# A change to a kernel

A Trainium2 kernel in Tile. Each change is traced through the code before it is run; then its result is given, and at the end why.

## The inputs

From the reference program:

~~~python
D_MODEL = 1024
BATCH = 1
SEQ = 4096
DEPTH = 1
DEC_BATCH = 1
DEC_SEQ = 32
PAST_LEN = 4096
CHUNK = 64
WINDOW = 128
D_MIX = D_MODEL
ATTN_WIDTH = D_MIX // 2
GLA_WIDTH = D_MIX - ATTN_WIDTH
HEAD_DIM = 64
N_HEADS = ATTN_WIDTH // HEAD_DIM
N_KV_HEADS = 2
GQA_GROUP = N_HEADS // N_KV_HEADS
ROT_DIM = HEAD_DIM // 4
ROPE_THETA = 500000.0
GLA_HEADS = 4
GLA_DV = GLA_WIDTH // GLA_HEADS
GLA_DK = GLA_DV // 2
GLA_RANK = 16
GATE_TAU = 16.0
NORM_EPS = 1e-6
IN_SIZES = (N_HEADS * HEAD_DIM, N_KV_HEADS * HEAD_DIM, N_KV_HEADS * HEAD_DIM, ATTN_WIDTH,
            GLA_HEADS * GLA_DK, GLA_HEADS * GLA_DK, GLA_WIDTH, GLA_WIDTH, GLA_RANK)
D_IN = sum(IN_SIZES)
kernel_name = 'hymba_swa_sink_gla_streaming_step'
_drawn_inputs = setup_inputs
def setup_inputs(seed: int = 0) -> dict:
    key = jax.random.key(seed)
    ks = jax.random.split(key, 13)
    nrm = jax.random.normal
    f32 = jnp.float32
    return {
        'x_prompt': nrm(ks[0], (BATCH, SEQ, D_MODEL), f32),
        'x_sample': nrm(ks[1], (DEC_BATCH, DEC_SEQ, D_MODEL), f32),
        'cache_k': nrm(ks[2], (DEPTH, DEC_BATCH, WINDOW, N_KV_HEADS, HEAD_DIM), f32),
        'cache_v': nrm(ks[3], (DEPTH, DEC_BATCH, WINDOW, N_KV_HEADS, HEAD_DIM), f32),
        'state_gla': 0.5 * nrm(ks[4], (DEPTH, DEC_BATCH, GLA_HEADS, GLA_DK, GLA_DV), f32),
        'norm_pre_w': 1.0 + 0.01 * nrm(ks[5], (DEPTH, D_MODEL), f32),
        'w_in': nrm(ks[6], (DEPTH, D_MODEL, D_IN), f32) * (D_MODEL ** -0.5),
        'attn_sinks': 0.5 * nrm(ks[7], (DEPTH, N_HEADS), f32),
        'w_gk_up': nrm(ks[8], (DEPTH, GLA_RANK, GLA_HEADS * GLA_DK), f32) * (GLA_RANK ** -0.5),
        'b_gk': 0.1 * nrm(ks[9], (DEPTH, GLA_HEADS * GLA_DK), f32),
        'gla_norm_w': 1.0 + 0.01 * nrm(ks[10], (DEPTH, GLA_DV), f32),
        'w_out': nrm(ks[11], (DEPTH, D_MIX, D_MODEL), f32) * (D_MIX ** -0.5),
        'norm_post_w': 1.0 + 0.01 * nrm(ks[12], (DEPTH, D_MODEL), f32),
    }
def setup_inputs(seed=0):
    import zlib
    import numpy as np
    out = dict(_drawn_inputs(seed))
    spreads = {}
    factors = {'norm_pre_w': 3.659,
     'attn_sinks': 64.0,
     'gla_norm_w': 38.265,
     'norm_post_w': 46.317,
     'cache_k': 8.0,
     'cache_v': 8.0,
     'state_gla': 3.75}
    for name, (base, spread) in spreads.items():
        noise = np.random.default_rng([zlib.crc32(name.encode()), seed]).standard_normal(out[name].shape)
        drawn = base * np.exp(spread * noise) if base else spread * noise
        out[name] = __import__('jax').numpy.asarray(drawn.astype(out[name].dtype))
    for name, factor in factors.items():
        out[name] = (out[name] * factor).astype(out[name].dtype)
    return out
~~~

## The kernel

This version passes the check below. Parts that the changes do not touch are left out, as marked.

~~~python
from contextlib import ExitStack
import concourse.bass as bass
import concourse.tile as tile
from concourse import mybir
from concourse.masks import make_identity
from concourse._compat import with_exitstack
F32 = mybir.dt.float32
BF16 = mybir.dt.bfloat16
U8 = mybir.dt.uint8
F32R = mybir.dt.float32r
I32 = mybir.dt.int32
AF = mybir.ActivationFunctionType
ALU = mybir.AluOpType
AX = mybir.AxisListType
PSUM = bass.MemoryType.PSUM
DRAM = bass.MemoryType.DRAM
P = 128
D = 1024
KC = D // P
SEQ = 4096
# ... lines 21 to 27 stand in the diff
@with_exitstack
def hybrid_kernel(
    ctx: ExitStack,
    tc: tile.TileContext,
    x: bass.AP,
    xT: bass.AP,
    w_in: bass.AP,
    w_out: bass.AP,
    npre: bass.AP,
    npost: bass.AP,
    gnw: bass.AP,
    bgk: bass.AP,
    wup: bass.AP,
    sinks: bass.AP,
    ckT: bass.AP,
    cv: bass.AP,
    state: bass.AP,
# ... lines 45 to 51 stand in the diff
    nsp: bass.AP,
    nks: bass.AP,
    nvs: bass.AP,
    nss: bass.AP,
):
    nc = tc.nc
    T = SEQ + NS
    NBLK = SEQ // TB
    LAST = NBLK - 1
    SB = NBLK // 2
    XB = TB + NS
    wp = ctx.enter_context(tc.tile_pool(name="wp", bufs=1))
    cp = ctx.enter_context(tc.tile_pool(name="cp", bufs=1))
    xp = ctx.enter_context(tc.tile_pool(name="xp", bufs=6))
    sp = ctx.enter_context(tc.tile_pool(name="sp", bufs=3))
    wk = ctx.enter_context(tc.tile_pool(name="wk", bufs=1))
    dp = ctx.enter_context(tc.tile_pool(name="dp", bufs=1, space=DRAM))
    pm = ctx.enter_context(tc.tile_pool(name="pm", bufs=4, space=PSUM))
    pc = ctx.enter_context(tc.tile_pool(name="pc", bufs=4, space=PSUM))
    mixg_d = dp.tile([512, T], F32, name="mixg_d")
    mixa_d = dp.tile([512, T], F32, name="mixa_d")
    rs_d = dp.tile([T, 1], F32, name="rs_d")
    BUFS = {"A": (2048, 6), "B": (2048, 6), "C": (2048, 6), "D": (2048, 6), "E": (4096, 3), "F": (1024, 10)}
    def tl(tag, shape, name, dt=F32):
        n = 2 if dt == BF16 else 4
        for d_ in shape[1:]:
            n *= d_
        assert n <= BUFS[tag][0], (name, n)
        return wk.tile(shape, dt, name=name, tag=tag, bufs=BUFS[tag][1])
    def mm_bank(name):
        return pm.tile([P, 512], F32, name=name, tag="mm")
    def ch_bank(name):
        return pc.tile([P, 512], F32, name=name, tag="ch")
    nc.scalar.preload_act_table_set("natural_log_exp_and_others")
    npre_sb = cp.tile([P, KC], F32, name="npre_sb")
    nc.sync.dma_start(npre_sb, npre)
    def rsqrt_mean(out, ssum, n, width, tag):
        rows, n_ = ssum.shape
        w_ = sp.tile([P, 4, width], F32, name=f"w_{tag}", tag=f"rw{width}", bufs=2)
        v, l, r0, q = [w_[:rows, j, :n_] for j in range(4)]
        nc.vector.tensor_scalar(v, ssum, 1.0 / n, EPS, op0=ALU.mult, op1=ALU.add)
        nc.scalar.activation(l, v, AF.Ln)
        nc.scalar.activation(r0, l, AF.Exp, scale=-0.5)
        nc.vector.tensor_tensor(q, r0, r0, op=ALU.mult)
        nc.vector.tensor_tensor(q, q, v, op=ALU.mult)
        nc.vector.tensor_scalar(q, q, -0.5, 1.5, op0=ALU.mult, op1=ALU.add)
        nc.vector.tensor_tensor(out, r0, q, op=ALU.mult)
    def split(hi, lo, src, eng=None):
        nc.scalar.activation(hi, src, AF.Copy)
        (eng or nc.vector).tensor_tensor(lo, src, hi.bitcast(F32), op=ALU.subtract)
    def split_w(hi, lo, st, scale):
        nc.scalar.activation(hi, st, AF.Copy, scale=scale)
        nc.vector.scalar_tensor_tensor(lo, st, scale, hi.bitcast(F32), op0=ALU.mult, op1=ALU.subtract)
    def stage():
        return xp.tile([P, 2 * XB], F32, name="xst", tag="xst", bufs=3)
    def wa_tiles(pre):
        return [[wp.tile([P, 512], F32R, name=f"{pre}a{k}{s}", tag=f"wa{k}{s}") for s in "hl"] for k in range(KC)]
    def wb_tiles(pre):
        return [[wp.tile([P, 768], F32R, name=f"{pre}b{k}{s}", tag=f"wb{k}{s}") for s in "hl"] for k in range(KC)]
    def load_x(blk, pre, srcs):
        nt = XB if (blk == SB and pre != "o") else TB
        t0 = blk * TB
        hs, ls = [], []
        for h in range(KC // 2):
            st = stage()[:, : 2 * nt].rearrange("p (c t) -> p c t", t=nt)
            src = srcs[h // 2][h % 2 * 2 * P : (h % 2 * 2 + 2) * P].rearrange("(c p) t -> p c t", p=P)
            nc.sync.dma_start(st[:, :, :TB], src[:, :, t0 : t0 + TB])
            if nt == XB:
                nc.sync.dma_start(st[:, :, TB:], src[:, :, SEQ:T])
            hi = xp.tile([P, 2, XB], F32R, name=f"{pre}xh", tag="xh")
            lo = xp.tile([P, 2, XB], F32R, name=f"{pre}xl", tag="xl")
            split(hi[:, :, :nt], lo[:, :, :nt], st, nc.gpsimd)
# ... lines 124 to 126 left out
    def stack_tile(pre):
        t_ = tl("E", [P, KC, P], f"{pre}stk", F32R)
        nc.gpsimd.memset(t_.bitcast(F32), 0.0)
        return t_
    def stack_sample(pre, hs, ls):
        t_ = stack_tile(pre)
        for k in range(KC):
            nc.gpsimd.tensor_copy(t_[:, k, 0:NS], hs[k][:, TB:XB].bitcast(F32))
            nc.gpsimd.tensor_copy(t_[:, k, NS : 2 * NS], ls[k][:, TB:XB].bitcast(F32))
        return t_
    def load_stack(pre, srcs):
        t_ = stack_tile(pre)
        for h in range(2):
            st = stage()[:, : 4 * NS].rearrange("p (c t) -> p c t", t=NS)
            nc.sync.dma_start(st, srcs[h][:, SEQ:T].rearrange("(c p) t -> p c t", p=P))
# ... lines 142 to 151 left out
    def proj_N(pss, w_of, passes_of):
        for k in range(KC):
            passes = passes_of(k)
            cols = 0
            for i, (a, hl) in enumerate(passes):
                for g, ps in enumerate(pss):
                    nc.tensor.matmul(ps, a, w_of(k, hl, g), start=(k == 0 and i == 0),
                                     stop=(k == KC - 1 and i == len(passes) - 1))
                    cols += ps.shape[1]
            yield cols / 2.4
    def tile_passes(hs, ls, t):
        ts_ = slice(t * P, t * P + P)
        return lambda k: ((hs[k][:, ts_], 0), (hs[k][:, ts_], 1), (ls[k][:, ts_], 0))
    def stack_passes(stk):
        return lambda k: ((stk[:, k], 0), (stk[:, k], 1))
    def unstack(outs):
        zs = []
        for o_ in outs:
            wd = o_.shape[1]
# ... lines 171 to 178 left out
    G = {}
    def gla_consts():
        ident = cp.tile([P, P], F32, name="ident")
# ... lines 182 to 204 left out
        for t_ in gts + bd + sbd:
            nc.gpsimd.memset(t_.bitcast(F32), 0.0)
        for t_ in ats:
# ... lines 208 to 212 left out
        G.update(ident=ident, gnw=gnw_sb, bgk=bgk_sb, msk=msk, rst=rst, wu=wu, gts=gts, ats=ats, bd=bd, sbd=sbd, p=Sp, s=Ss, nb=0, nt=0)
# ... lines 214 to 219 left out
        G.update(wa=wa)
    def gla_weights_b():
        wb = wb_tiles("g")
        wc = [wp.tile([P, KC, 272], F32R, name=f"gc{s}", tag=f"wc{s}") for s in "hl"]
# ... lines 224 to 233 left out
        G.update(wb=wb, wc=wc)
    def load_gla(blk):
# ... lines 236 to 238 left out
        for key, t0, n in [("p", blk * TB, TB)] + ([("s", SEQ, NS)] if blk == SB else []):
            ntl, pt = max(1, n // P), min(n, P)
# ... lines 241 to 249 left out
            R = xp.tile([P, min(n, TB)], F32, name="R" + key, tag="R" + key, bufs=1)
# ... lines 251 to 255 left out
    def gla_proj(blk, loaded):
        hs, ls, rss = loaded
        last = blk == SB
        wa, wb, wc = G["wa"], G["wb"], G["wc"]
        keys = [("p", blk * TB, TB)] + ([("s", SEQ, NS)] if last else [])
        cs = []
        for (key, t0, n), (rs, R) in zip(keys, rss):
# ... lines 263 to 273 left out
        for j, nm in ((0, "q"), (1, "k")):
            sc = 0.125 if j == 0 else 1.0
            ps = None
            for c2 in range(2):
                cc = (2 * j + c2) * P
                w_of = lambda k: (wa[k][0][:, cc : cc + P], wa[k][1][:, cc : cc + P])
                if last:
                    ps = mm_bank("psb")
# ... lines 282 to 285 left out
                        nc.vector.scalar_tensor_tensor(qk_tile(c, nm)[:, c2, :n], ps[:, off : off + n], sc, c["R"][:, :n], op0=ALU.mult, op1=ALU.mult)
                        off += n
                else:
                    ps = mm_bank("psb") if ps is None else ps
# ... lines 290 to 298 left out
    def gla_proj_s(blk, loaded):
# ... lines 300 to 302 left out
    def gla_proj_n(c, passes_of):
        wb, wc = G["wb"], G["wc"]
        if True:
            pt = min(c["n"], P)
            c["gl"] = []
            for i in range(max(1, c["n"] // P)):
                pss = [mm_bank("psn") for _ in range(3)]
# ... lines 310 to 333 left out
    def gla_chain(c):
        key, t0, n, qf, kf = c["key"], c["t0"], c["n"], c["q"], c["k"]
        ident, bgk_sb = G["ident"], G["bgk"]
        ntl, pt = max(1, n // P), min(n, P)
# ... lines 338 to 355 left out
        nc.scalar.activation(ta, ta, AF.Exp, scale=-1.0)
        nc.scalar.activation(ta, ta, AF.Ln, bias=1.0)
# ... lines 358 to 370 left out
        nc.scalar.activation(tb, ta, AF.Exp, scale=1.0 / 16)
        nc.scalar.activation(ta, ta, AF.Exp, scale=-1.0 / 16)
        nc.scalar.activation(fm, cm, AF.Exp, scale=1.0 / 16)
# ... lines 374 to 385 left out
        def scores(i):
            tw = slice(i * P, i * P + P)
            at = G["ats"][G["nt"] % 2]
            G["nt"] += 1
            for d_, s_ in zip(bd, (qh, ql)):
                for e_ in range(2):
                    r_ = slice(64 * e_, 64 * e_ + 64)
# ... lines 393 to 401 left out
            kn = tl("F", [P, 256], "kn")
# ... lines 403 to 406 left out
        def outputs(i, at, kn):
            tw = slice(i * P, i * P + P)
# ... lines 409 to 411 left out
            for e_ in range(2):
                r_ = slice(64 * e_, 64 * e_ + 64)
                split(sbd[0][r_, :, e_, :], sbd[1][r_, :, e_, :], Sm[r_])
            pu = ch_bank("pu")[:, :256].rearrange("p (a e) -> p a e", a=2)
            for h in range(4):
                p_, b_ = h // 2, 64 * (h % 2)
                nc.tensor.matmul(pu[b_ : b_ + 64, p_, :], kn[:, h * 64 : (h + 1) * 64], vf[:, h * P : (h + 1) * P], start=True, stop=True)
            Sn = tl("F", [P, 2, P], "Sn")
            nc.vector.tensor_tensor(Sn, pu, Sm, op=ALU.add)
            nc.vector.tensor_tensor(Sn, Sn, el[:, :, i].unsqueeze(2).to_broadcast([P, 2, P]), op=ALU.mult)
            G[key] = Sn
            po = ch_bank("po")
            for p_ in range(2):
                for e_ in range(2):
                    h = 2 * p_ + e_
                    nc.tensor.matmul(po[:, h * P : (h + 1) * P], at[:, h, :], vf[:, h * P : (h + 1) * P], start=(e_ == 0), stop=False)
                for n_, (a_, b_) in enumerate(((qh, sbd[0]), (qh, sbd[1]), (ql, sbd[0]))):
                    nc.tensor.matmul(po[:, 256 * p_ : 256 * p_ + 256], a_[:, p_, tw], b_[:, p_], start=False, stop=(n_ == 2))
            og = tl("A", [P, 512], "og")[:pt]
            nc.scalar.activation(og, po[:pt], AF.Square)
            s4 = sp.tile([P, 4], F32, name="s4", tag="s4", bufs=2)[:pt]
            nc.vector.tensor_reduce(s4, og.rearrange("p (h e) -> p h e", h=4), axis=AX.X, op=ALU.add)
            rh = sp.tile([P, 4], F32, name="rh", tag="rh", bufs=2)[:pt]
            rsqrt_mean(rh, s4, P, 4, "h")
            for h in range(4):
                hs_ = slice(h * P, (h + 1) * P)
                nc.vector.scalar_tensor_tensor(og[:, hs_], po[:pt, hs_], rh[:, h : h + 1], sg[:, hs_], op0=ALU.mult, op1=ALU.mult)
            return og
        mx = tl("E", [P, 4, TB], "mxg")
        def mixT(i, og):
            px = ch_bank("px").rearrange("p (h t) -> p h t", t=P)
            for h in range(4):
                nc.tensor.transpose(px[:, h, :pt], og[:, h * P : (h + 1) * P], ident[:pt, :pt])
            nc.scalar.copy(mx[:, :, i * P : i * P + pt], px[:, :, :pt])
        yield 13000
        a0 = scores(0)
        yield 2500
        if ntl == 2:
            a1 = scores(1)
            yield 1300
        o0 = outputs(0, *a0)
        yield 2600
        if ntl == 2:
            o1 = outputs(1, *a1)
        yield 2600
        mixT(0, o0)
        yield 2600
        if ntl == 2:
            mixT(1, o1)
        nc.sync.dma_start(mixg_d[:, t0 : t0 + n].rearrange("(c p) t -> p c t", p=P), mx[:, :, :n])
        if key == "s":
            nc.sync.dma_start(nss, G["s"])
        elif c["blk"] == LAST:
            nc.sync.dma_start(nsp, G["p"])
    A = {}
    shuf = [(i + 8) % 16 if i < 16 else i for i in range(32)]
    def attn_weights_a():
        wa = wa_tiles("a")
        for k in range(KC):
            st = stage()[:, :512]
            nc.sync.dma_start(st, w_in[k * P : (k + 1) * P, 768:1280])
            split_w(wa[k][0], wa[k][1], st, npre_sb[:, k : k + 1])
        A.update(wa=wa)
    def attn_weights_b():
        wb = wb_tiles("a")
        for k in range(KC):
            for a_, b_ in ((512, 768), (0, 512)):
# ... lines 479 to 493 stand in the diff
            h0 = kb[64 * g : 64 * g + 64, g, 0, off : off + n]
            oth = 64 - 64 * g
            nc.scalar.activation(h0, src, AF.Copy)
# ... lines 497 to 507 stand in the diff
        hs, ls = loaded
        last = blk == SB
        t0 = blk * TB
        wa, wb = A["wa"], A["wb"]
        cs = [dict(key="p", t0=t0, n=TB, off=0, blk=blk, q=[])]
        if last:
            cs.append(dict(key="s", t0=SEQ, n=NS, off=TB, blk=blk, q=[]))
        for c in cs:
            n = c["n"]
            smp = c["key"] == "s"
            small = lambda nm, w_: sp.tile([P, w_], F32, name=nm, tag="s" + nm, bufs=1) if smp else tl("F", [P, TB], nm)
            c["R"], c["RC"], c["RS"] = [small(nm, NS)[:, :n] for nm in ("Ra", "RC", "RS")]
            row_scale(c["t0"], n, c["R"])
            nc.sync.dma_start(c["RC"], cosT[:, c["t0"] : c["t0"] + n])
            nc.sync.dma_start(c["RS"], sinT[:, c["t0"] : c["t0"] + n])
            nc.gpsimd.tensor_tensor(c["RC"], c["RC"], c["R"], op=ALU.mult)
            nc.gpsimd.tensor_tensor(c["RS"], c["RS"], c["R"], op=ALU.mult)
            c["sg"] = small("sg", 4 * NS).rearrange("p (c t) -> p c t", t=NS) if smp else tl("E", [P, 4, TB], "sgT")
        def rot(src, c):
            m, n = src.shape[1], c["n"]
            if n < P:
                raw, sw = [sp.tile([P, 1, NS], F32, name=nm + "s", tag=nm + "s", bufs=2) for nm in ("raw", "sw")]
            else:
                raw, sw = [tl("C", [P, 2, TB], nm)[:, :m, :n] for nm in ("raw", "sw")]
            nc.scalar.copy(raw, src)
            nc.vector.stream_shuffle(sw, raw, shuf)
            nc.gpsimd.tensor_tensor(sw, sw, c["RS"].unsqueeze(1).to_broadcast([P, m, n]), op=ALU.mult)
            nc.vector.tensor_tensor(raw, raw, c["RC"].unsqueeze(1).to_broadcast([P, m, n]), op=ALU.mult)
            nc.vector.tensor_tensor(raw, raw, sw, op=ALU.add)
            return raw
        def use_k(src, c):
            n = c["n"]
            kr = rot(src, c)[:, 0]
            c["kr"] = kr
            kb = wp.tile([P, 2, 2, P + TB], F32R, name="kb", tag="wch" if blk % 2 == (0 if c["key"] == "p" else 1) else "wcl")
            if c["key"] == "s":
# ... lines 544 to 575 stand in the diff
                m, n = src.shape[1], c["n"]
                jj = j
                xa = c["sg"][:, jj : jj + m, :n]
                nc.vector.tensor_tensor(xa, src, c["R"].unsqueeze(1).to_broadcast([P, m, n]), op=ALU.mult)
                e = sp.tile([P, 1, NS], F32, name="eas", tag="raws", bufs=2) if n < P else tl("C", [P, 2, TB], "ea")[:, :m, :n]
                nc.scalar.activation(e, xa, AF.Exp, scale=-1.0)
                nc.scalar.activation(e, e, AF.Ln, bias=1.0)
                nc.scalar.activation(e, e, AF.Exp, scale=-1.0)
                nc.gpsimd.tensor_tensor(xa, xa, e, op=ALU.mult)
            return use
        kvs = [(wb, 512, use_k), (wb, 640, use_v)]
        qs = [(wb, j * P, use_q) for j in range(4)]
        gs = [(wa, j * P, use_g(j)) for j in range(4)]
        pairs = [gs[:2], gs[2:], kvs, qs[:2], qs[2:]] if blk == 0 else [kvs, gs[:2], gs[2:], qs[:2], qs[2:]]
        for pair in pairs:
            if last:
                for w, cc, use in pair:
                    ps = mm_bank("psa")
                    yield from proj_T(ps[:, :XB], lambda k: (w[k][0][:, cc : cc + P], w[k][1][:, cc : cc + P]), hs, ls, XB)
                    for c in cs:
                        use(ps[:, c["off"] : c["off"] + c["n"]].unsqueeze(1), c)
            else:
                ps = mm_bank("psa").rearrange("p (c t) -> p c t", t=TB)
                for j, (w, cc, use) in enumerate(pair):
                    yield from proj_T(ps[:, j], lambda k: (w[k][0][:, cc : cc + P], w[k][1][:, cc : cc + P]), hs, ls, TB)
                if pair is kvs:
                    use_k(ps[:, 0:1], cs[0])
                    use_v(ps[:, 1:2], cs[0])
                else:
                    pair[0][2](ps, cs[0])
# ... lines 606 to 703 stand in the diff
        def store():
            nc.sync.dma_start(mixa_d[:, t0 : t0 + n].rearrange("(c p) t -> p c t", p=P), sgT[:, :, :n])
        units = [(i, g) for i in range(ntl) for g in range(2)]
        return [(scores, transp, values, i, g, store if (i, g) == units[-1] else None, vtransp if g == 0 else None) for i, g in units]
    pipe = []
    def attn_chain(c):
        U = 26400 / 22.5
        first = True
        for unit in (attn_units(c) if c is not None else [None, None]):
            if first and c is not None:
                yield 2 * U
            if unit is not None and unit[6] is not None:
                unit[6](unit[3])
            if unit is not None:
                pipe.append([unit, unit[0](unit[3], unit[4])])
            yield (1 if first and c is not None else 2) * U
            first = False
            if len(pipe) > (2 if unit is not None else 0) and len(pipe[0]) == 3:
                (_, _, val, i, g, store, _), _, pts = pipe.pop(0)
                val(i, g, pts)
                if store is not None:
                    store()
            yield U
            if len(pipe) > (1 if unit is not None else 0) and len(pipe[0 if unit is None else -2]) == 2:
                q = pipe[0 if unit is None else -2]
                q.append(q[0][1](q[0][3], q[0][4], q[1]))
            yield 2 * U
    O = {}
    def out_weights(half):
        if half == 0:
            ones_c = cp.tile([P, 1], F32, name="ones_c")
            nc.vector.memset(ones_c, 1.0)
            O.update(ones=ones_c, w=[None, None])
        O["w"][half] = (wa_tiles, wb_tiles)[half]("o")
        if True:
            for k in range(KC):
                st = stage()[:, :512]
                nc.sync.dma_start(st, w_out[k * P : (k + 1) * P, 512 * half : 512 * half + 512])
                d_ = O["w"][half][k]
                split_w(d_[0][:, :512], d_[1][:, :512], st, G["gnw"] if k >= 4 else O["ones"])
        if half == 1:
            npw = wp.tile([P, D], F32, name="npw", tag="wch")
            nc.sync.dma_start(npw, npost.to_broadcast([P, D]))
            O.update(npw=npw)
    def load_out(blk):
        if blk == NBLK:
            return load_stack("o", (mixa_d, mixg_d))
        return load_x(blk, "o", (mixa_d, mixg_d))
    def out_proj(blk, loaded):
        w, npw = O["w"], O["npw"]
        early = {}
        if blk == 0:
            for i in range(2):
                early[i] = [mm_bank("pso") for _ in range(2)]
                yield from proj_N(early[i][:1], lambda k, hl, g_: w[0][k][hl][:, :512], tile_passes(loaded[0], loaded[1], i))
        smp = blk == NBLK
        pt = NS if smp else P
        for i in range(1 if smp else 2):
            r0 = blk * TB + i * P
            xn = tl("E", [P, D], "xo")[:pt]
            nc.sync.dma_start(xn, x[r0 : r0 + pt])
            pss = early[i] if early else [mm_bank("pso") for _ in range(2)]
            passes = stack_passes(loaded) if smp else tile_passes(loaded[0], loaded[1], i)
            for g in (1,) if early else (0, 1):
                yield from proj_N([pss[g]], lambda k, hl, g_: w[g][k][hl][:, :512], passes)
            if smp:
                pss = unstack(pss)
            s2 = sp.tile([P, 2], F32, name="s2", tag="s2", bufs=2)[:pt]
            yt = [tl("A", [P, 512], "yt")[:pt] for g in range(2)]
            for g in range(2):
                nc.scalar.activation(yt[g], pss[g][:pt], AF.Square, accum_out=s2[:, g : g + 1])
            sm = sp.tile([P, 1], F32, name="sm", tag="sm", bufs=2)[:pt]
            nc.vector.tensor_tensor(sm, s2[:, 0:1], s2[:, 1:2], op=ALU.add)
            rp = sp.tile([P, 1], F32, name="rp", tag="rp", bufs=2)[:pt]
            rsqrt_mean(rp, sm, D, 1, "p")
            for g in range(2):
                gs = slice(512 * g, 512 * g + 512)
                nc.vector.scalar_tensor_tensor(yt[g], pss[g][:pt], rp, npw[:pt, gs], op0=ALU.mult, op1=ALU.mult)
                nc.gpsimd.tensor_tensor(yt[g], yt[g], xn[:, gs], op=ALU.add)
                nc.sync.dma_start(y[r0 : r0 + pt, gs], yt[g])
        return []
    phases = []
    for b in range(NBLK):
        phases.append((load_gla, gla_proj, gla_chain, b))
        if b == SB:
            phases.append((None, gla_proj_s, gla_chain, None))
    for b in range(NBLK):
        phases.append((load_attn, attn_proj, attn_chain, b))
    for b in range(NBLK // 2):
        phases.append((load_out, out_proj, None, b))
    phases.append((load_out, out_proj, None, NBLK))
    for b in range(NBLK // 2, NBLK):
        phases.append((load_out, out_proj, None, b))
    def chains(before, fn, cs, flush):
        yield from before or ()
        for c in cs:
            yield from fn(c)
        if flush:
            yield from fn(None)
    with tc.manual_schedule(engines={mybir.EngineType.PE}):
        nxt = load_gla(0)
        gla_weights_a()
        gla_consts()
        gla_weights_b()
        chain = None
        for s_, (ld, pj, ch, b) in enumerate(phases):
            cur = nxt
            if (pj, b) == (gla_proj, LAST):
                attn_weights_a()
                attn_consts()
            if (pj, b) == (attn_proj, 0):
                attn_weights_b()
            if (pj, b) == (attn_proj, LAST):
                out_weights(0)
            if (pj, b) == (out_proj, 0):
                out_weights(1)
            if pj is not gla_proj_s:
                later = [p for p in phases[s_ + 1 :] if p[0] is not None]
                nxt = later[0][0](later[0][3]) if later else None
            box = []
            def filler():
                box.append((yield from pj(b, cur)))
            fl = filler()
            credit = 0.0
            while chain is not None and not box:
                want = next(chain, None)
                if want is None:
                    chain = None
                    break
                credit -= want
                while credit < 0 and not box:
                    credit += next(fl, 0.0)
            for _ in fl:
                pass
            if ch is not None:
                if chain is not None and pj is not gla_proj_s:
                    for _ in chain:
                        pass
                    chain = None
                chain = chains(chain, ch, box[0], (pj, b) == (attn_proj, LAST))
        for _ in chain or ():
            pass
def _consts(np):
    T = SEQ + NS
    e = (-np.arange(8, dtype=np.float32) * np.float32(2.0 / 16)).astype(np.float64)
    inv = (500000.0 ** e).astype(np.float32)
    ang = (np.arange(T).astype(np.float32)[:, None] * inv[None, :]).astype(np.float64)
    cos, sin = np.cos(ang).astype(np.float32), np.sin(ang).astype(np.float32)
    cosT = np.ones((P, T), np.float32)
    sinT = np.zeros((P, T), np.float32)
    for h in range(2):
        b = 64 * h
        cosT[b : b + 8] = cos.T
        cosT[b + 8 : b + 16] = cos.T
        sinT[b : b + 8] = -sin.T
# ... lines 859 to 877 stand in the diff
        "w_in": g["w_in"][0],
        "w_out": g["w_out"][0],
        "npre": g["norm_pre_w"][0].reshape(KC, P).T,
        "npost": g["norm_post_w"],
# ... lines 882 to 895 stand in the diff
        "y": (SEQ + NS, D),
        "nkp": (P, P),
        "nvp": (P, P),
        "nsp": (P, 2, P),
        "nks": (NS, P),
        "nvs": (NS, P),
        "nss": (P, 2, P),
    }
    nc = _bacc.Bacc("TRN2", target_bir_lowering=False, num_devices=1)
    args = [nc.dram_tensor(k, a.shape, mybir.dt.from_np(a.dtype), kind="ExternalInput").ap() for k, a in arrs.items()]
    args += [nc.dram_tensor("out_" + k, s, F32, kind="ExternalOutput").ap() for k, s in outs.items()]
# ... lines 907 to 909 left out
    o = {k: np.asarray(r["out_" + k]) for k in outs}
    st = lambda a: a.transpose(1, 0, 2).reshape(1, 1, 4, 64, P)
    return (
        o["y"][None, :SEQ],
        o["y"][None, SEQ:],
        o["nkp"].reshape(1, 1, P, 2, 64),
        o["nvp"].reshape(1, 1, P, 2, 64),
        st(o["nsp"]),
        o["nks"].reshape(1, 1, NS, 2, 64),
        o["nvs"].reshape(1, 1, NS, 2, 64),
        st(o["nss"]),
    )
~~~

## The check

Each version is built for the chip and then run in the instruction-level simulator with its race detector on. The run must end, and the outputs must be finite and agree with the reference within bounds. A version can fail by a data race, a semaphore race, a deadlock, NaN or inf, wrong values, a read of memory that it has not written, or a refusal by the build. The simulator fills memory that was never written with NaN and refuses most reads of bytes that still belong to an earlier tile. Tile gives a tile its slot at its first write; tiles of one tag take their slots in the order in which the code first writes them, while other ready work may be reordered; a deadlock over slots is found when the kernel is built.

## Change 1, to the kernel above

~~~diff
--- before.py
+++ after.py
@@ -21,7 +21,6 @@
 NS = 32
 TB = 256
 EPS = 1e-6
-NEG = -1e30
 NA = 1280
 NG = 1552
 NN = 1040
@@ -45,7 +44,6 @@
     cosT: bass.AP,
     sinT: bass.AP,
     causal: bass.AP,
-    wmask: bass.AP,
     y: bass.AP,
     nkp: bass.AP,
     nvp: bass.AP,
@@ -479,15 +477,12 @@
                 st = stage()[:, : b_ - a_]
                 nc.sync.dma_start(st, w_in[k * P : (k + 1) * P, a_:b_])
                 split_w(wb[k][0][:, a_:b_], wb[k][1][:, a_:b_], st, npre_sb[:, k : k + 1])
-        A.update(wb=wb, kb=None, v=None)
+        A.update(wb=wb, kb=None, v=(None, None))
     def attn_consts():
-        sk = cp.tile([P, 8], F32, name="sk")
-        nc.sync.dma_start(sk, sinks.to_broadcast([P, 8]))
-        sk8 = cp.tile([P, 8], F32, name="sk8")
-        nc.vector.tensor_scalar(sk8, sk, 8.0, None, op0=ALU.mult)
-        wm = cp.tile([P, 256], F32, name="wm")
-        nc.sync.dma_start(wm, wmask[0])
-        A.update(sk=sk, sk8=sk8, wm=wm)
+        sk = cp.tile([P, 4], F32, name="sk")
+        for e_ in range(2):
+            nc.sync.dma_start(sk[64 * e_ : 64 * e_ + 64], sinks[:, e_ * 4 : e_ * 4 + 4].to_broadcast([64, 4]))
+        A.update(sk=sk)
     def kv_split(kf, kb, off, n):
         for g in range(2):
             src = kf[64 * g : 64 * g + 64, :n]
@@ -497,11 +492,6 @@
             nc.scalar.activation(kb[oth : oth + 64, g, 0, off : off + n], src, AF.Copy)
             nc.vector.tensor_tensor(kb[64 * g : 64 * g + 64, g, 1, off : off + n], src, h0.bitcast(F32), op=ALU.subtract)
             nc.vector.tensor_tensor(kb[oth : oth + 64, g, 1, off : off + n], src, h0.bitcast(F32), op=ALU.subtract)
-    def v_split(vn, rows):
-        v2 = tl("F", [P, 2, 2, 64], "v2", F32R)
-        vv = vn.rearrange("p (g d) -> p g d", g=2)
-        split(v2[:rows, :, 0, :], v2[:rows, :, 1, :], vv)
-        return v2
     def load_attn(blk):
         return load_x(blk, "a", (xT[0:512], xT[512:1024]))
     def attn_proj(blk, loaded):
@@ -544,32 +534,35 @@
                 kc = tl("F", [P, P], "kc")
                 nc.sync.dma_start(kc, ckT)
                 kv_split(kc, kb, 0, P)
-            elif blk == 0:
-                nc.gpsimd.memset(kb[:, :, :, 0:P].bitcast(F32), 0.0)
-            else:
+            elif blk > 0:
                 nc.gpsimd.tensor_copy(kb[:, :, :, 0:P], A["kb"][:, :, :, TB : TB + P].bitcast(F32))
             if c["key"] == "p":
                 A["kb"] = kb
             kv_split(kr, kb, P, n)
             c["kb"] = kb
         def use_v(src, c):
-            c["vT"] = (sp.tile([P, NS], F32, name="vTs", tag="vTs", bufs=1) if c["key"] == "s" else tl("F", [P, TB], "vT"))[:, : c["n"]]
-            nc.vector.tensor_tensor(c["vT"], src[:, 0], c["R"], op=ALU.mult)
+            n = c["n"]
+            c["vT"] = sp.tile([P, 64], F32, name="vTs", tag="vTs", bufs=1) if n < P else tl("F", [P, TB], "vT")
+            if n < P:
+                nc.gpsimd.memset(c["vT"], 0.0)
+            nc.vector.tensor_tensor(c["vT"][:, :n], src[:, 0], c["R"], op=ALU.mult)
         def use_q(src, c):
             n = c["n"]
             qr = rot(src, c)
             for b in range(qr.shape[1]):
                 if n < P:
                     if not c["q"]:
-                        c["qall"] = tl("E", [P, 4, 2, P], "q2s", F32R)
+                        c["qall"] = tl("D", [P, 4, 1, 2, 64], "q2s", F32R)
                         nc.gpsimd.memset(c["qall"].bitcast(F32), 0.0)
                     q2 = c["qall"][:, len(c["q"])]
                 else:
-                    q2 = tl("D", [P, 2, TB], "q2", F32R)
+                    q2 = tl("D", [P, 4, 2, 64], "q2", F32R)
+                tw = min(n, 64)
                 for e_ in range(2):
                     r_, o_ = slice(64 * e_, 64 * e_ + 64), slice(64 - 64 * e_, 128 - 64 * e_)
-                    nc.scalar.activation(q2[r_, e_, :n], qr[r_, b], AF.Copy)
-                    nc.vector.tensor_tensor(q2[o_, e_, :n], qr[r_, b], q2[r_, e_, :n].bitcast(F32), op=ALU.subtract)
+                    qv = qr[r_, b].rearrange("p (s t) -> p s t", t=tw)
+                    nc.scalar.activation(q2[r_, :, e_, :tw], qv, AF.Copy)
+                    nc.vector.tensor_tensor(q2[o_, :, e_, :tw], qv, q2[r_, :, e_, :tw].bitcast(F32), op=ALU.subtract)
                 c["q"].append(q2)
         def use_g(j):
             def use(src, c):
@@ -606,98 +599,130 @@
         return cs
     def attn_units(c):
         key, t0, n, blk, kb, sgT = c["key"], c["t0"], c["n"], c["blk"], c["kb"], c["sg"]
-        ident, sk, sk8 = G["ident"], A["sk"], A["sk8"]
-        ntl, pt = max(1, n // P), min(n, P)
-        if key == "s":
+        ident, sk = G["ident"], A["sk"]
+        smp = key == "s"
+        ntl, nu, pt = max(1, n // P), min(2, (n + 63) // 64), min(n, P)
+        if smp:
             cvt = tl("F", [P, P], "cvt")
             nc.sync.dma_start(cvt, cv)
-            vs = [v_split(cvt, P)]
-        elif blk == 0:
-            v2 = tl("F", [P, 2, 2, 64], "v2", F32R)
-            nc.gpsimd.memset(v2.bitcast(F32), 0.0)
-            vs = [v2]
-            wm1 = tl("F", [P, 256], "wm1")
-            nc.sync.dma_start(wm1, wmask[1])
+            vp = tl("F", [P, 2, 2, 64], "v2", F32R)
+            vv = cvt.rearrange("p (g d) -> p g d", g=2)
+            split(vp[:, :, 0, :], vp[:, :, 1, :], vv)
+            vs = [(vp, None)]
         else:
             vs = [A["v"]]
         def vtransp(i):
-            pv = ch_bank("pvt")
-            nc.tensor.transpose(pv[:pt, :P], c["vT"][:, i * P : i * P + pt], ident)
-            fin = key == "s" or (blk == LAST and i == ntl - 1)
+            pv = ch_bank("pvt").rearrange("p (s c) -> p s c", c=P)
+            v2, vd = tl("F", [P, 2, 2, 64], "v2", F32R), tl("B", [P, 2, 2, 2, 64], "vd", F32R)
+            if not smp:
+                nc.tensor.transpose(pv[:, 0], c["vT"][:, i * P : i * P + P], ident)
+            for s_ in range(nu):
+                o_ = i * P + 64 * s_
+                nc.tensor.transpose(pv[:, 1 + s_], c["vT"][:, o_ : o_ + 64].unsqueeze(1).to_broadcast([P, 2, 64]), ident)
+            fin = smp or (blk == LAST and i == ntl - 1)
             if fin:
-                nc.tensor.transpose(pv[:pt, P : 2 * P], c["kr"][:, i * P : i * P + pt], ident)
-            vn = tl("F", [P, 2 * P], "vn")[:pt]
-            wd = 2 * P if fin else P
-            nc.scalar.copy(vn[:, :wd], pv[:pt, :wd])
-            if fin:
-                nc.sync.dma_start(nvp if key == "p" else nvs, vn[:, :P])
-                nc.sync.dma_start(nkp if key == "p" else nks, vn[:, P:])
-            vs.append(v_split(vn[:, :P], pt))
-            if key == "p":
+                nc.tensor.transpose(pv[:pt, 3], c["kr"][:, i * P : i * P + pt], ident)
+                vn = tl("F", [P, 2 * P], "vn")[:pt]
+                nc.scalar.copy(vn[:, :P], pv[:pt, 1 if smp else 0])
+                nc.scalar.copy(vn[:, P:], pv[:pt, 3])
+                nc.sync.dma_start(nvs if smp else nvp, vn[:, :P])
+                nc.sync.dma_start(nks if smp else nkp, vn[:, P:])
+            pvg = pv.rearrange("p s (g d) -> p s g d", g=2)
+            if not smp:
+                split(v2[:, :, 0, :], v2[:, :, 1, :], pvg[:, 0])
+            split(vd[:, :nu, :, 0, :], vd[:, :nu, :, 1, :], pvg[:, 1 : 1 + nu])
+            vs.append((v2, vd))
+            if not smp:
                 A["v"] = vs[-1]
-        nk = P + pt
+        def parts(i, u):
+            o_ = i * P
+            if not smp and blk == 0 and i == 0:
+                return (o_ + P, 64, None, 0) if u == 0 else (o_ + P, P, 0, None)
+            if u == 0:
+                return (o_, P + min(pt, 64), 0, P)
+            return (o_ + 64, P + 64, 64, 0)
         def scores(i, g):
-            wm = wm1 if (blk == 0 and i == 0) else A["wm"]
-            mx = sp.tile([P, 4], F32, name="mx", tag="mx")[:pt]
-            ll = sp.tile([P, 4], F32, name="ll", tag="ll")[:pt]
+            mx = sp.tile([P, 2, 2], F32, name="mx", tag="mx")
+            ll = sp.tile([P, 2, 2], F32, name="ll", tag="ll")
             pps = []
-            for b in range(2):
-                ps = ch_bank("pss").rearrange("p (c k) -> p c k", c=2)
-                pp = tl("A", [P, 2, 256], "pp")
-                for e_ in range(2):
-                    a_ = c["q"][2 * g + b][:, e_, i * P : i * P + P]
-                    nc.tensor.matmul(ps[:, e_, :nk], a_, kb[:, g, 0, i * P : i * P + nk], start=True, stop=False)
-                    nc.tensor.matmul(ps[:, e_, :nk], a_, kb[:, g, 1, i * P : i * P + nk], start=False, stop=True)
-                for e_ in range(2):
-                    hl = 2 * b + e_
-                    nc.vector.tensor_tensor_reduce(pp[:pt, e_, :nk], ps[:pt, e_, :nk], wm[:pt, :nk], 1.0, sk8[:pt, 4 * g + hl : 4 * g + hl + 1],
-                                                   op0=ALU.add, op1=ALU.max, accum_out=mx[:, hl : hl + 1])
+            pss = []
+            for u in range(nu):
+                ps = ch_bank("pss")[:, :384].rearrange("p (b k) -> p b k", b=2)
+                k0, nk, _, _ = parts(i, u)
+                for b in range(2):
+                    a_ = c["q"][2 * g + b][:, 2 * i + u].rearrange("p e t -> p (e t)")
+                    for hl in range(2):
+                        nc.tensor.matmul(ps[:, b, :nk], a_, kb[:, g, hl, k0 : k0 + nk], start=(hl == 0), stop=(hl == 1))
+                nc.vector.tensor_reduce(mx[:, u], ps[:, :, :nk], axis=AX.X, op=ALU.max)
+                pss.append(ps)
+            skb = sk[:, 2 * g : 2 * g + 2].unsqueeze(1).to_broadcast([P, nu, 2])
+            nb = sp.tile([P, 2, 2], F32, name="nb", tag="nb")
+            nc.vector.scalar_tensor_tensor(nb[:, :nu], mx[:, :nu], 0.125, skb, op0=ALU.mult, op1=ALU.max)
+            es = sp.tile([P, 2, 2], F32, name="es", tag="es")
+            nc.vector.tensor_tensor(es[:, :nu], skb, nb[:, :nu], op=ALU.subtract)
+            nc.vector.tensor_scalar(nb[:, :nu], nb[:, :nu], -1.0, None, op0=ALU.mult)
+            nc.scalar.activation(es[:, :nu], es[:, :nu], AF.Exp)
+            for u in range(nu):
+                nk = parts(i, u)[1]
+                pp = tl("A", [P, 2, 192], "pp")
+                if nk % 64:
+                    nc.gpsimd.memset(pp, 0.0)
+                for b in range(2):
+                    nc.scalar.activation(pp[:, b, :nk], pss[u][:, b, :nk], AF.Exp, scale=0.125, bias=nb[:, u, b : b + 1], accum_out=ll[:, u, b : b + 1])
                 pps.append(pp)
-            gs = slice(4 * g, 4 * g + 4)
-            nb = sp.tile([P, 4], F32, name="nb", tag="nb")[:pt]
-            nc.vector.tensor_scalar(nb, mx, -0.125, None, op0=ALU.mult)
-            es = sp.tile([P, 4], F32, name="es", tag="es")[:pt]
-            nc.vector.tensor_tensor(es, nb, sk[:pt, gs], op=ALU.add)
-            for hl in range(4):
-                pv_ = pps[hl // 2][:pt, hl % 2, :nk]
-                nc.scalar.activation(pv_, pv_, AF.Exp, scale=0.125, bias=nb[:, hl : hl + 1], accum_out=ll[:, hl : hl + 1])
-            nc.scalar.activation(es, es, AF.Exp)
-            nc.vector.tensor_tensor(ll, ll, es, op=ALU.add)
-            nc.vector.reciprocal(ll, ll)
-            for hl in range(4):
-                pv_ = pps[hl // 2][:pt, hl % 2, :nk]
-                nc.vector.tensor_scalar(pv_, pv_, ll[:, hl : hl + 1], None, op0=ALU.mult)
+            nc.vector.tensor_tensor(ll[:, :nu], ll[:, :nu], es[:, :nu], op=ALU.add)
+            nc.vector.reciprocal(ll[:, :nu], ll[:, :nu])
+            for u in range(nu):
+                nk = parts(i, u)[1]
+                for b in range(2):
+                    nc.vector.tensor_scalar(pps[u][:, b, :nk], pps[u][:, b, :nk], ll[:, u, b : b + 1], None, op0=ALU.mult)
             return pps
         def transp(i, g, pps):
-            out = []
-            for kbk in range(2):
-                kn = P if kbk == 0 else pt
-                px = ch_bank("ppT").rearrange("p (h t) -> p h t", t=P)
-                for hl in range(4):
-                    nc.tensor.transpose(px[:kn, hl, :pt], pps[hl // 2][:pt, hl % 2, kbk * P : kbk * P + kn], ident[:pt, :pt])
-                ph = tl("B", [P, 4, P], "ph", F32R)[:kn, :, :pt]
-                pl = tl("B", [P, 4, P], "pl", F32R)[:kn, :, :pt]
-                split(ph, pl, px[:kn, :, :pt])
-                out.append((ph, pl, kn))
-            return out
+            pf = mm_bank("ppF").rearrange("p (u t) -> p u t", u=2)
+            px = mm_bank("ppC").rearrange("p (u t) -> p u t", u=2)
+            fu, cu = [], []
+            for u in range(nu):
+                _, _, fo, co = parts(i, u)
+                for b in range(2):
+                    if fo is not None:
+                        nc.tensor.transpose(pf[:, u, b * P : b * P + P], pps[u][:, b, fo : fo + P], ident)
+                    if co is not None:
+                        nc.tensor.transpose(px[:64, u, b * P : b * P + P], pps[u][:, b, co : co + 64], ident)
+                if fo is not None:
+                    fu.append(u)
+                if co is not None:
+                    cu.append(u)
+            ph = tl("B", [P, 2, 256], "ph", F32R)
+            pl = tl("B", [P, 2, 256], "pl", F32R)
+            pd = tl("B", [P, 2, 256], "pd", F32R)
+            f_, c_ = slice(fu[0], fu[-1] + 1), slice(cu[0], cu[-1] + 1)
+            split(ph[:, f_], pl[:, f_], pf[:, f_])
+            nc.scalar.activation(pd[:64, c_], px[:64, c_], AF.Copy)
+            nc.vector.tensor_tensor(pd[64:, c_], px[:64, c_], pd[:64, c_].bitcast(F32), op=ALU.subtract)
+            return ph, pl, pd
         oTs = {}
         def values(i, g, pts):
             if i not in oTs:
                 oTs[i] = tl("C", [P, 4, P], "oT")
             oT = oTs[i]
-            po = ch_bank("poT").rearrange("p (h t) -> p h t", t=P)
-            m = 0
-            for kbk, (ph, pl, kn) in enumerate(pts):
-                va = vs[i + kbk][:kn, g].rearrange("p a d -> p (a d)")
-                for mv in (ph, pl):
-                    nc.tensor.matmul(po[:, :, :pt], va, mv, start=(m == 0), stop=(m == 3))
-                    m += 1
-            ol = tl("C", [64, 4, P], "ol")[:, :, :pt]
-            nc.scalar.copy(ol, po[64:128, :, :pt])
+            ph, pl, pd = pts
+            po = mm_bank("poT").rearrange("p (u t) -> p u t", u=2)
+            for u in range(nu):
+                _, _, fo, co = parts(i, u)
+                ms = []
+                if fo is not None:
+                    va = vs[i + u][0][:, g].rearrange("p a d -> p (a d)")
+                    ms += [(va, ph), (va, pl)]
+                if co is not None:
+                    ms.append((vs[i + 1 - u][1][:, u, g].rearrange("p a d -> p (a d)"), pd))
+                for m, (va, mv) in enumerate(ms):
+                    nc.tensor.matmul(po[:, u], va, mv[:, u], start=(m == 0), stop=(m == len(ms) - 1))
+            ol = tl("C", [64, 2, 256], "ol")[:, :nu]
+            nc.scalar.copy(ol, po[64:128, :nu])
+            pov, olv = [t_.rearrange("p u (b e t) -> p u b e t", b=2, e=2) for t_ in (po[0:64, :nu], ol)]
             for e_ in range(2):
-                nc.vector.tensor_tensor(oT[64 * e_ : 64 * e_ + 64, 2 * g : 2 * g + 2, :pt],
-                                        po[0:64].rearrange("p (b e) t -> p b e t", e=2)[:, :, e_, :pt],
-                                        ol.rearrange("p (b e) t -> p b e t", e=2)[:, :, e_], op=ALU.add)
+                ov = oT[64 * e_ : 64 * e_ + 64, 2 * g : 2 * g + 2, : 64 * nu].rearrange("p b (u t) -> p u b t", u=nu)
+                nc.vector.tensor_tensor(ov, pov[:, :, :, e_], olv[:, :, :, e_], op=ALU.add)
             if g == 1:
                 ts_ = slice(i * P, i * P + pt)
                 nc.gpsimd.tensor_tensor(sgT[:, :, ts_], sgT[:, :, ts_], oT[:, :, :pt], op=ALU.mult)
@@ -859,19 +884,14 @@
         sinT[b + 8 : b + 16] = sin.T
     j, i = np.arange(P)[:, None], np.arange(P)[None, :]
     causal = (j <= i).astype(np.int32)
-    wmask = np.zeros((3, P, 256), np.float32)
-    wmask[0, :64, 192:] = NEG
-    wmask[0, 64:, :64] = NEG
-    wmask[1] = wmask[0]
-    wmask[1, :, :128] = NEG
-    return cosT, sinT, causal, wmask
+    return cosT, sinT, causal
 def kernel(**inputs):
     import numpy as np
     import concourse.bacc as _bacc
     from concourse.bass_utils import run_bass_kernel_spmd as _run
     g = {k: np.asarray(v) for k, v in inputs.items()}
     x = np.concatenate([g["x_prompt"][0], g["x_sample"][0]], axis=0)
-    cosT, sinT, causal, wmask = _consts(np)
+    cosT, sinT, causal = _consts(np)
     arrs = {
         "x": x,
         "xT": x.T,
@@ -882,14 +902,13 @@
         "gnw": g["gla_norm_w"][0].reshape(P, 1),
         "bgk": g["b_gk"][0].reshape(2, P).T,
         "wup": g["w_gk_up"][0],
-        "sinks": g["attn_sinks"],
+        "sinks": g["attn_sinks"][0].reshape(4, 2).T.reshape(1, 8),
         "ckT": g["cache_k"][0, 0].reshape(P, P).T,
         "cv": g["cache_v"][0, 0].reshape(P, P),
         "state": g["state_gla"][0, 0].reshape(2, P, P).transpose(1, 0, 2),
         "cosT": cosT,
         "sinT": sinT,
         "causal": causal,
-        "wmask": wmask,
     }
     arrs = {"in_" + k: np.ascontiguousarray(v) for k, v in arrs.items()}
     outs = {
~~~

### Trace

1. The diff, hunk by hunk.
- NEG, the `wmask` argument, its host table and `wm`/`wm1` go.
- `A["v"]` starts as `(None, None)`. `sk` becomes [128,4], one half of the partitions per head parity, with the host array reordered to match.
- `v_split` goes. Block 0 no longer zeroes `kb[..., 0:P]`.
- `use_v`: the sample tile is 64 wide and zeroed. `use_q`: `q2` becomes [P,4,2,64], and `qall` moves from tag E to D.
- `vtransp`: one ch bank in four quarters; new tile `vd` in tag B.
- `scores`: units of 64 queries, with `pp` [P,2,192].
- `transp`: `ppF`, `ppC` from `mm_bank`; `ph`, `pl`, `pd` in B. `values`: `poT` from `mm_bank`.

2. Sinks. Host `reshape(4, 2).T` puts head 2j+e at e*4+j. The kernel loads e*4..e*4+4 into partitions 64e.., and `scores` takes columns 2g..2g+2, which is head 4g+2b+e. That equals the old `4 * g + hl` with `hl = 2 * b + e_`. The order is right.

3. Does block 0 read the unwritten `kb[..., 0:P]`? For i=0, `parts` gives k0=128 with nk=64 (u=0) and nk=128 (u=1). For i=1, k0=128 with nk=192 and k0=192 with nk=192, ending at 384, the width of `kb`. No column below 128 is read, and the next block copies only 256..383. `return (o_ + P, 64, None, 0)` closes it.

4. Do keys and values pair up?
- Middle tile, u=0: keys 0..191 relative, `fo=0` with `vs[i][0]`, `co=128` with `vs[i+1][1][:,0]`.
- u=1: keys 64..255, `fo=64` covers 128..255 with `vs[i+1][0]`, and `co=0` covers 64..127 with `vs[i][1][:,1]`.
- These match the removed mask.
- Block 0, i=0: u=0 uses `vs[1][1]` and u=1 uses `vs[1][0]`, so the None entries are not touched.
- Sample: `vs[0][0]=vp`, `vs[1][1]=vd`, and `v2` is unused.

5. Sample padding. nk=160, and 160 % 64 = 32, so `nc.gpsimd.memset(pp, 0.0)` runs and columns 160..191 are zero before `co=128` reads 64 columns. `vT` is zeroed to 64 columns. `qall` is 4·1·2·64·4 = 2048 bytes and memset whole, so the unused query columns are zero. The softmax there stays finite: `nb = max(0, sink)`, and the denominator is positive.

6. The softmax itself: `nb = max(mx/8, sk)`, `es = exp(sk - nb)`, then `nb` is negated and used as the bias. Every exponent is at most about zero, so no overflow appears.

7. Tag B has 6 slots. Per unit n the order is `vtransp` (g=0), `scores` n, `values` n-2, `transp` n-1. At the write of `vd_i` the live tiles are `vd_{i-2}`, `vd_{i-1}` and three of `pts(i-1,0)`, so the new one is the sixth. `values` then frees three before `transp` writes three. With the sample between tiles the count is again 6 at most. It fits exactly.

8. Tag D has 6 slots. SB writes five, so one slot remains when SB+1 begins. Its second `q2` needs unit (1,0)'s scores, emitted at about 11U, while the q projections come at about 60% of 22.5U or later. The releases precede them.

9. The broadcast transpose `...unsqueeze(1).to_broadcast([P, 2, 64])` is a step-0 free dimension on a 128-column operand. The Trainium skill puts partitions in dim 0 and lets later dims be element steps, and nothing printed refuses it. The builder's own shape check is not visible, so a small doubt remains.

10. The pm pool. It has `bufs=4` and one tag, "mm". Previously only projections used it; now `ppF`, `ppC` and `poT` do too, interleaved with the projections. PE order is fixed as written by `tc.manual_schedule(engines={mybir.EngineType.PE})`. In ordinary attention phases a partial `psa` plus `ppF` plus `ppC` makes three, which leaves one. Is there a phase that holds more?

11. `out_proj(0)` does. Its `early` path writes `early[0][0]`, then `early[1][0]`, then with `for g in (1,) if early` writes `early[0][1]`. `early[0][0]` is released only after `scalar_tensor_tensor(yt[g], pss[g]...)`, which needs `rp`, hence `s2` of both halves, hence all eight k of `early[0][1]`. `early[1][0]` is held longer still. So while `early[0][1]` is partly accumulated, three of the four banks are held, and their release needs PE matmuls not yet emitted.

12. Is a `transp` emitted inside that stretch? The attention chain of LAST starts when `out_proj(0)` starts, with `credit = 0.0`. U = 26400/22.5 = 1173.3. `pipe` still holds the two last units of the preceding block, the older with its pts. Chain events, by cumulative wants:
- 2U: `vtransp`, scores (0,0). 3U: values. 4U: transp of the newer unit.
- 6U: scores (0,1). 8U: values. 9U: transp of (0,0).

13. Filler by hand. `tile_passes` has three passes of 512 columns over one bank, so each yield is 1536/2.4 = 640. `early[0][0]` takes yields 1–8, `early[1][0]` 9–16, and `early[0][1]` 17–24.
- At 4U = 4693, eight yields are out: only `early[0][0]` is held, so `ppF` and `ppC` fit.
- At 8U = 9387, fifteen yields: two held, and `poT` fits.
- At 9U = 10560, `while credit < 0` needs 17 yields (16 give 10240). Yield 17 has issued k=0 of `early[0][1]`. Three banks are held.

14. Then `transp(0,0)` of block LAST: u=0 has fo=0, co=128. The first PE transpose writes `pf` and takes the fourth bank (once `poT` is freed by its ACT and Vector reads). The next writes `px[:64, ...]`, a fifth tile. `pf` is freed only by `split(ph[:, f_], pl[:, f_], pf[:, f_])`, which covers u=0 and u=1, so it waits for transposes that PE order places after the blocked one. The three `early` banks wait for matmuls of yields 18 and later, also behind it. No other engine can release a bank, so the cycle is closed.

15. Could reordering avoid it? Non-PE work may move, but the PE sequence is fixed and 4 banks cannot hold 5 open tiles. The old `transp` took `ppT` from the ch pool, so these banks never met the early ones. The 8-versus-17 yield count leaves no latitude, because costs and wants are constants in the code.

16. Weighing. The arithmetic, masks, sinks, B and D counts hold. The transpose with a broadcast operand is a minor unknown. The pm shortage at the boundary of attention and output projection follows on any schedule that keeps PE order, and slot cycles are found at build time. The forecast is a deadlock over "mm" slots.

Verdict before the run: it deadlocks (chance of passing: 7 in 100).

### Result

The version was refused by the build.

~~~text
AssertionError: matmul: the stationary operand (lhsT) lowers to [[256, 128], [0, 2], [1, 64]], which must be a [K, M] pattern with exactly one free dimension (got 3 dims including the partition dim); slice or rearrange lhsT so its free dims merge (the compiler back end: "RHS AP can only have one free dimension")
  line 854, in hybrid_kernel: want = next(chain, None)
  line 825, in chains: yield from fn(c)
  line 741, in attn_chain: unit[6](unit[3])
  line 621, in vtransp: nc.tensor.transpose(pv[:, 1 + s_], c["vT"][:, o_ : o_ + 64].unsqueeze(1).to_broadcast([P, 2, 64]), ident)
~~~

## Trying a fix

The message names line 621: `c["vT"][:, o_ : o_ + 64].unsqueeze(1).to_broadcast([P, 2, 64])` lowers to `[[256, 128], [0, 2], [1, 64]]`. Steps 0 and 1 cannot merge, yet the stationary operand may have one free dimension. Step 9 left this as a small doubt. Both partition halves of `pv[:, 1 + s_]` still need the same 64 tokens, because `pd` stacks high and low parts; two plain transposes supply that. Other printed stationary operands merge. Recounting also confirms steps 11 to 14: at 9U, 10560, 17 yields of 640 are out, so three "mm" banks hold `early` sums while `ppF` and `ppC` need two of four. `ppC` therefore moves to the ch pool, where both old `ppT` banks lived; `ppF` then takes the fourth "mm" bank.

~~~diff
--- before.py
+++ after.py
@@ -619,5 +619,6 @@
             for s_ in range(nu):
                 o_ = i * P + 64 * s_
-                nc.tensor.transpose(pv[:, 1 + s_], c["vT"][:, o_ : o_ + 64].unsqueeze(1).to_broadcast([P, 2, 64]), ident)
+                for b_ in (0, 64):
+                    nc.tensor.transpose(pv[b_ : b_ + 64, 1 + s_], c["vT"][:, o_ : o_ + 64], ident)
             fin = smp or (blk == LAST and i == ntl - 1)
             if fin:
@@ -680,5 +681,5 @@
         def transp(i, g, pps):
             pf = mm_bank("ppF").rearrange("p (u t) -> p u t", u=2)
-            px = mm_bank("ppC").rearrange("p (u t) -> p u t", u=2)
+            px = ch_bank("ppC").rearrange("p (u t) -> p u t", u=2)
             fu, cu = [], []
             for u in range(nu):
~~~

Each stationary operand now has 64 adjacent columns, and outputs starting at partition 64 already occur in `pu`. With `ppC` in ch, the stretch at 9U needs exactly four "mm" banks. The ch pool carries one bank per `transp`, against two before the change, and `pss` drains without a later matmul. The risks are the exact count of six in tag B, the sample's never written `v2`, and left-out lines. A pass is more likely than not. Chance of passing: 77 in 100.

The patched version was refused by the build.

~~~text
DOES NOT COMPILE: (Matmult: I-8956)Source Kernel "kernel:"File "kernel.py",line 622 [INTERNAL_ERROR] [NCC_IBIR151] PSUM partition on transpose matrix multiplication outputs must be 0, got partition 64 instead!
[cut]
~~~

### A second try, on top of the first

The first try cured the free-dimension refusal, and the build now gets as far as the compiler back end, so no slot deadlock stopped it; but its patch fell short. NCC_IBIR151 at line 622 says that a transpose output must start at PSUM partition 0 and got 64. That is the loop's second pass, `b_ = 64`, writing `pv[64:128, 1 + s_]`; the rest of the message is cut. The other printed transposes write `pv[:, 0]`, `pv[:pt, 3]`, `pf[:, u]`, `px[:64, u]` and the GLA `px[:, h, :pt]`, all from partition 0. The upper half still needs the same 64 tokens. A plain matmul against `ident` computes that transpose, and `pu[b_ : b_ + 64, p_, :]` shows F32 matmuls starting at 64. The lower half stays a transpose, so the sample's value output keeps its path.

~~~diff
--- before.py
+++ after.py
@@ -619,6 +619,6 @@
             for s_ in range(nu):
                 o_ = i * P + 64 * s_
-                for b_ in (0, 64):
-                    nc.tensor.transpose(pv[b_ : b_ + 64, 1 + s_], c["vT"][:, o_ : o_ + 64], ident)
+                nc.tensor.transpose(pv[:64, 1 + s_], c["vT"][:, o_ : o_ + 64], ident)
+                nc.tensor.matmul(pv[64:, 1 + s_], c["vT"][:, o_ : o_ + 64], ident, start=True, stop=True)
             fin = smp or (blk == LAST and i == ntl - 1)
             if fin:
~~~

The matmul has a [128, 64] stationary operand, a [128, 128] identity and a [64, 128] output, the shape rule `pu` already meets. Its `start=True` clears written-bits, not data, and nothing in `pv` accumulates later. Slot counts do not change. The values at partition 64 pass through an F32 product with ones and zeros, and any rounding meets only the low part of the weights. Another back-end rule or a wrong value remains possible, yet passing is likely. Chance of passing: 86 in 100.

The patched version passed the check.

The run confirms both edits together, though not on a chip; the `ppC` move was never run alone, so the deadlock stays a count. The patch cures the fault and keeps the change; it gives up one ch bank for `ppC`. "two plain transposes supply that" was false: the second may not start at partition 64. "already occur in `pu`" is true of matmuls only. "`pss` drains without a later matmul" was also too wide: `nb` takes the maxima of both units, so the first `pss` waits for the matmuls of the second, and only then do both drain without a later one.

## Why change 1 failed

Two rules come from the refusals. The first refused the change: the stationary operand must be a [K, M] pattern with exactly one free dimension, and `nc.tensor.transpose` passes its data as that operand. Two dimensions merge only where the outer step equals the inner step times the inner count, here 64, so a step of 0 cannot.

The second rule refused only the first try: an F32 PE transpose must write from PSUM partition 0, while a plain F32 matmul may start at 64. The change itself wrote `pv[:, 1 + s_]`, from partition 0. Before the change `vtransp` read `c["vT"][:, i * P : i * P + pt]`, one contiguous run, and wrote `pv[:pt, :P]`, from partition 0. The first rule was broken when `vd` wanted the same tokens in both halves.

On a chip. The build refuses this version, so no program exists and nothing reaches a chip.

On a chip. The build refuses this version, so no program exists and nothing reaches a chip.

The trace in hindsight. Step 9 stood on the right line and went wrong. It named the step-0 dimension and let it go as "nothing printed refuses it", so the absence of a printed rule was taken as near permission. The rule on partitions in dim 0 does not settle how many free dimensions a stationary operand may have. The printed code gave a hint: the changed operands are flattened, `rearrange("p e t -> p (e t)")` for `a_` and `rearrange("p a d -> p (a d)")` for `va`. This one alone could not be.

Step 16 then ranked the slot cycle first, though a refusal while tracing comes before scheduling.

The deadlock of steps 11 to 15 was not run. Its counts hold on recount: 17 yields at 9U, three banks held, two more wanted, four available. The patched version does not have it, because `ppC` is a ch bank and `ppF` alone takes the fourth "mm" bank.

To carry over. When a change feeds a matmul or PE transpose a broadcast or reshaped stationary operand, write out its [step, count] pairs and check that the free dimensions merge into one; a step-0 repeat in front of a step-1 run does not. Check also that each F32 PE transpose writes from PSUM partition 0; a plain F32 matmul against the identity can write from 64.
